# A change to a kernel

A Trainium2 kernel in raw Bass. Each change is traced through the code before it is run; then its result is given, and at the end why.

## The inputs

From the reference program:

~~~python
D_MODEL = 1024
BATCH = 1
SEQ = 512
DEPTH = 2
N_A_LAYERS = DEPTH // 2
N_B_LAYERS = DEPTH - N_A_LAYERS
EPS = 1e-6
CHUNK = 128
A_WIDTH = 2 * D_MODEL
A_GROUP_WIDTH = 256
A_GROUPS = A_WIDTH // A_GROUP_WIDTH
HEAD_DIM = 128
DILATED_GROUPS = ((128, 1), (512, 4), (2048, 16))
N_GROUPS = len(DILATED_GROUPS)
Q_HEADS_PER_GROUP = D_MODEL // HEAD_DIM
KV_HEADS_PER_GROUP = 2
Q_PER_KV = Q_HEADS_PER_GROUP // KV_HEADS_PER_GROUP
N_Q_HEADS = N_GROUPS * Q_HEADS_PER_GROUP
N_KV_HEADS = N_GROUPS * KV_HEADS_PER_GROUP
B_WIDTH = Q_HEADS_PER_GROUP * HEAD_DIM
BAND = 128
DEPTH_2 = 1
HEAD_DIM_2 = 64
FOX_HEADS = 8
DIFF_HEADS = 4
FOX_WIDTH = FOX_HEADS * HEAD_DIM_2
DIFF_WIDTH = DIFF_HEADS * 2 * HEAD_DIM_2
MIX_WIDTH = FOX_WIDTH + DIFF_WIDTH
IN_WIDTH = 3 * FOX_WIDTH + FOX_HEADS + 3 * DIFF_WIDTH
D_FF = ((8 * D_MODEL // 3 + 255) // 256) * 256
BLOCK_Q = 128
_drawn_inputs = setup_inputs
def setup_inputs(seed=0):
    out = dict(first_inputs(seed))
    for name, value in second_inputs(seed + 1).items():
        if name != "x":
            out[name + "_2"] = value
    return out
def setup_inputs(seed=0):
    import zlib
    import numpy as np
    out = dict(_drawn_inputs(seed))
    spreads = {}
    factors = {'a_ada_b': 8.0,
     'a_norm_g': 4.894,
     'a_sgu_g': 8.0,
     'a_b_spatial': 8.0,
     'kv_ada_b': 8.0,
     'kv_norm_g': 8.0,
     'k_norm_g': 8.0,
     'b_ada_b': 8.0,
     'b_norm_g': 8.0,
     'b_q_norm_g': 8.0,
     'ln1_g_2': 42.424,
     'ln2_g_2': 42.761,
     'b_f_2': 192.487,
     'fox_qk_g_2': 59.235,
     'diff_qk_g_2': 64.0,
     'diff_lam_2': 3.196,
     'diff_norm_g_2': 200.0}
    for name, (base, spread) in spreads.items():
        noise = np.random.default_rng([zlib.crc32(name.encode()), seed]).standard_normal(out[name].shape)
        drawn = base * np.exp(spread * noise) if base else spread * noise
        out[name] = __import__('jax').numpy.asarray(drawn.astype(out[name].dtype))
    for name, factor in factors.items():
        out[name] = (out[name] * factor).astype(out[name].dtype)
    return out
~~~

## The kernel

This version passes the check below. Parts that the changes do not touch are left out, as marked.

~~~python
import math
import numpy as np
import concourse.bass as bass
from concourse import mybir
from concourse.alu_op_type import AluOpType as ALU
F32 = mybir.dt.float32
F32R = mybir.dt.float32r
ACT = mybir.ActivationFunctionType
AX = mybir.AxisListType.X
P = 128
TOK = 512
TB = TOK // P
DM = 1024
KT = DM // P
# ... lines 15 to 32 left out
W_OUTB = W_B + 16
W_Q2 = W_OUTB + 4
W_OUT2 = W_Q2 + 12
# ... lines 36 to 113 left out
def program(nc, d):
# ... lines 115 to 128 left out
    h_hi = at("h_hi", [P, KT, TOK], off_h, F32R)
    h_lo = at("h_lo", [P, KT, TOK], off_h + 16 * KB, F32R)
    w_raw = [at(f"w_raw{s}", [P, 2048], take(8 * KB)) for s in range(2)]
# ... lines 132 to 146 left out
    wv_hi = [at(f"wv_hi{s}", [P, 2048], off_whi[s] - 64, F32R) for s in range(2)]
# ... lines 148 to 168 left out
    half_r = at("half_r", [P, P], take(4 * P), F32R)
# ... lines 170 to 276 left out
    G = [nc.alloc_psum_tensor(f"acc{n}", [P, TOK], F32) for n in range(4)]
# ... lines 278 to 289 left out
    w_loaded = [sem("w_loaded0"), sem("w_loaded1")]
# ... lines 291 to 298 left out
    hi_done, lo_done, lo_half_done = sem("hi_done"), sem("lo_done"), sem("lo_half_done")
    mm_done, acc_freed, v_gelu_done = sem("mm_done"), sem("acc_freed"), sem("v_gelu_done")
# ... lines 301 to 337 left out
    def norm2(t, mi):
        return N_2 + 4 * t + max(0, t - 1) + mi
# ... lines 340 to 345 left out
    V_CHUNKS = (*range(2, 8), *range(W_KV + 1, W_B, 2), *(W_Q2 + 3 * t + 2 for t in range(4)))
    def weights_at(u, par):
        if isinstance(u, int) and 2 * u + par in V_CHUNKS:
            return wv_hi[par], wv_lo[par]
# ... lines 350 to 352 left out
    def block_of(i, n):
        return w_raw[FAST[i][2] % 2][:, TOK * n:TOK * n + TOK]
# ... lines 355 to 374 left out
        before = sum(2 if kind == 2 else 1 for kind, qb in UNITS2[:u])
        return before, before % 2
    block = nc.Block()
    with block:
        @block.sync
        def _(sp):
            weights, ada_weights = d["weights"], d["ada"]
            def load(u, par, used=2048):
                src = weights[bass.ds(2 * u + par, 1), :, 0:used].rearrange("a p n -> p (a n)")
                sp.lower_ap_dma(src)
                ge(sp, lo_done, 2 * u + par - 3)
                sp.dma_start(w_raw[par][:, 0:used], src).then_inc(w_loaded[par], 16)
# ... lines 387 to 471 left out
            for w in range(W_KV + 2, W_KV + 6):
                load(*divmod(w, 2))
# ... lines 474 to 477 left out
            with sp.Fori(W_KV // 2 + 3, W_Q2 // 2) as u:
                for par in range(2):
                    load(u, par)
            with sp.Fori(W_Q2 // 2, W_GU1 // 2 + 3) as u:
                for par in range(2):
                    load(u, par)
            def tail_load(n):
# ... lines 485 to 487 left out
                if kind == "whole":
                    sp.wait_ge(lo_done, before - 1)
                else:
                    sp.wait_ge(part_lo_done, PART_AT[before, B22])
                sp.dma_start(w_raw[n % 2][:, 0:used], src).then_inc(w_loaded[n % 2], 16)
# ... lines 493 to 499 left out
        def _(pool):
# ... lines 501 to 512 left out
            nc.gpsimd.memset(half_r[:, :].bitcast(F32), 0.0).then_inc(half_zeroed, 1)
# ... lines 514 to 517 left out
            for e in range(2):
# ... lines 519 to 521 left out
                nc.gpsimd.memset(half_r[part, part].bitcast(F32), 1.0).then_inc(half_ready, 1)
# ... lines 523 to 543 left out
        def _(act):
            eps_col = eps_tile[:, :]
            def to_hi(u, par, used=2048):
                act.wait_ge(w_loaded[par], 16 * u)
                if not (isinstance(u, int) and 2 * u + par == 2):
                    act.wait_ge(mm_done, 4 * u + 2 * par - 2)
                nc.scalar.activation(weights_at(u, par)[0][:, 0:used], w_raw[par][:, 0:used], ACT.Copy).then_inc(hi_done, 1)
# ... lines 551 to 563 left out
            def h_round(e, shift, dilate, kts=range(KT), h=h_hi):
# ... lines 565 to 569 left out
            def shift_row(i, n):
                act.wait_ge(bias_done, i + 1)
                nc.scalar.activation(sh_row[:, 0:n * P], AD[0:2, 0:n * P], ACT.Copy).then_inc(sh_row_out, 1)
            def x_round(i, m, dilate=False):
                act.wait_ge(gs_done, (1, 3, 4)[i])
                if dilate:
                    nc.scalar.activation(four(h_hi[:, m, :]), dilated(x[:, m, :]), ACT.Identity, scale=gscale[:, m:m + 1]).then_inc(xghi_done, 1)
# ... lines 577 to 591 left out
            for kt in range(KT):
                if kt == KT - 1:
                    to_hi(1, 0)
# ... lines 595 to 599 left out
                nc.scalar.activation(h_hi[:, kt, :], h_full[:, kt, :], ACT.Copy).then_inc(hhi_done, 1)
            def v_chunk(u, par, first=False):
                n = 2 * u + par - W_V
                for hb in range(2):
                    act.wait_ge(mm_done, 4 * u + 2 * par + hb + 1)
# ... lines 605 to 619 left out
            to_hi(1, 1)
# ... lines 621 to 623 left out
            to_hi(2, 0)
            v_chunk(1, 0)
            v_chunk(1, 1)
            for u in range(2, W_UZ // 2):
                for par in range(2):
                    to_hi(*next_chunk(u, par))
# ... lines 630 to 639 left out
            def uz_pair(u):
                j = 2 * u - W_UZ
                for par in range(2):
                    to_hi(*next_chunk(u, par))
                    act.wait_ge(mm_done, 4 * u + 2 * par + 1)
                    ge(act, uz_done, j + par - 1)
                    nc.scalar.activation(gelu_u[par][:, :], G[2 * par][:, :], ACT.Gelu_apprx_tanh).then_inc(gelu_done, 1)
                    act.wait_ge(mm_done, 4 * u + 2 * par + 2)
# ... lines 648 to 650 left out
                    nc.scalar.activation(y_hi[:, j + par, :], mixed[par][:, :], ACT.Copy).then_inc(yhi_done, 1)
# ... lines 652 to 657 left out
            for m in range(KT):
                to_hi(*divmod(W_OUTA + m + 1, 2))
                if m == KT - 1:
                    to_hi(W_KV // 2, 1)
# ... lines 662 to 667 left out
            to_hi(W_KV // 2 + 1, 0)
            act.wait_ge(bias_ready, 1)
            for half in range(2):
                act.wait_ge(acc_freed, 2 * W_KV - 15 + half)
                square(pre[half], sq_hi_k[half], sq[half], w_shift[:, half:half + 1])
                if half == 0:
                    to_hi(W_KV // 2 + 1, 1)
            rstd_start(N_K, NB[:, :], P, True)
            rstd_start(N_K + 1, NB[:, :], P)
            for c in range(1, NKV // 2):
                u = W_KV // 2 + c
                for par in range(2):
                    tiles = (4 * c + 2 * par - 4, 4 * c + 2 * par - 3)
                    if (c, par) != (1, 0):
                        to_hi(*next_chunk(u, par))
                    if par == 0:
                        act.wait_ge(mm_done, 4 * u + 1)
# ... lines 685 to 687 left out
                    if par == 0:
                        act.wait_ge(mm_done, 4 * u + 2)
# ... lines 690 to 693 left out
            def head(n, p, mho, attend, project):
# ... lines 695 to 698 left out
                def z_start():
                    act.wait_ge(mm_done, 2 * w0)
# ... lines 701 to 704 left out
                    nc.scalar.activation(z_b[1 - p][:, :], G[1][:, :], ACT.Copy).then_inc(z_freed, 1)
# ... lines 706 to 711 left out
                                         accum_out=row_stat[:, 0, 1, 4 + c:5 + c]).then_inc(exp_done, 1)
                def joint_exp():
                    act.wait_ge(far_ready, m + 1)
                    nc.scalar.activation(row_part[:, :, :], row_far[:, :, :], ACT.Exp).then_inc(far_exp, 1)
                def turn_copy(m, c):
                    act.wait_ge(turn_done, 4 * m + c + 1)
                    ge(act, pv_done, 4 * m + c - 1)
                    width = P * len(TURNS[c])
                    nc.scalar.activation(p_t[c % 2][:, 0:width], (T0, T1)[c % 2][:, 0:width], ACT.Copy).then_inc(pt_act, 1)
                def squares(mi):
                    act.wait_ge(mm_done, 2 * w0 + mi + 1)
                    act.wait_ge(sum_done, k + mi)
                    square(G[mi % 2], sq_hi_q, sq[0])
                if mho is not None:
                    for c in (2, 3):
                        turn_copy(m - 1, c)
                if attend:
                    z_start()
                    exps(0)
                    exps(1)
                if project:
                    to_hi(u0, 1)
                else:
                    to_hi(*divmod(W_OUTB + 1, 2))
                if attend:
                    exps(2)
                    exps(3)
                if mho is not None:
                    out_round(n, p, mho)
                if project:
                    squares(0)
                    rstd_start(k, NB[:, :], P)
                if attend:
                    joint_exp()
                if project:
                    squares(1)
                    rstd_start(k + 1, NB[:, :], P)
                    to_hi(u0 + 1, 0)
                    squares(2)
                if attend:
                    for c in range(2 if project else 4):
                        turn_copy(m, c)
                if project:
                    rstd_start(k + 2, NB[:, :], P)
            def out_round(n, p, mho):
                act.wait_ge(head_out, n - 1)
                nc.scalar.activation(yb_hi[:, mho + 4 * p, :], yb[:, :], ACT.Copy).then_inc(ybhi_done, 1)
            head(0, 0, None, False, True)
            head(1, 1, None, True, True)
            head(2, 0, 0, True, True)
            with act.Fori(2, QH // 2) as i:
                head(2 * i - 1, 1, i - 2, True, True)
                head(2 * i, 0, i - 1, True, True)
            head(QH - 1, 1, QH // 2 - 2, True, True)
            head(QH, 0, QH // 2 - 1, True, False)
            out_round(QH + 1, 1, QH // 2 - 1)
            for c in range(4):
                if c < 3:
                    to_hi(*divmod(W_OUTB + c + 2, 2))
                else:
                    act.wait_ge(wf_zeroed, 1)
                    act.wait_ge(small_loaded, 64)
                    nc.scalar.activation(wf_two[:, :, 0:8], wf_raw[:, :, :], ACT.Copy).then_inc(wfhi_done, 1)
                for m in (2 * c, 2 * c + 1):
                    if m == KT - 1:
                        u, par = divmod(W_Q2 + 1, 2)
                        act.wait_ge(w_loaded[par], 16 * u)
                        act.wait_ge(mm_done, 4 * u + 2 * par - 2)
                        nc.scalar.activation(weights_at(u, par)[0][:, 0:1024], w_raw[par][:, 0:1024], ACT.Copy).then_inc(gate_hi_half, 1)
                    square_x(2, m, 2 * W_OUTB - 15 + m)
                    if m == KT - 1:
                        nc.scalar.activation(weights_at(u, par)[0][:, 1024:2048], w_raw[par][:, 1024:2048], ACT.Copy).then_inc(hi_done, 1)
                    x_round(1, m)
            rstd_start(N_X2, NB[:, :], DM, True)
            h_round(3, SHIFT_1, False, range(KT))
            act.wait_ge(bias_ready, 2)
            act.wait_ge(acc_freed, 2 * W_Q2 - 15)
            square(pre[2], sq_hi_2, sq[0], w_shift[:, 0:1])
            def head_square(mi, bank):
                k = norm2(0, mi)
# ... lines 792 to 798 stand in the diff
            nc.scalar.activation(gate_exp[:, :], gate_abs[:, :], ACT.Exp, scale=-1.0).then_inc(fgate_act, 1)
            rstd_start(norm2(0, 0), NB[:, :], 64, True)
            head_square(1, G[1])
            act.preload_act_table_set("natural_log")
            act.wait_ge(fgate_act, 2)
            nc.scalar.activation(gate_ln[:, :], gate_exp[:, :], ACT.Ln, bias=ones[0:8, 0:1]).then_inc(fgate_act, 1)
            act.preload_act_table_set("natural_log_exp_and_others")
            def turn2_copy(n):
                act.wait_ge(turn2_done, n + 1)
                width = (UNITS2[n % 12][1] + 1) * P
                nc.scalar.activation(pt_2[n % 3][:, 0:width], T0[:, 0:width], ACT.Copy).then_inc(pt2_done, 1)
            def fox_round(a):
                act.wait_ge(pv2_done, 12 * a + 12)
                nc.scalar.activation(m_hi[:, a, :], AD[:, :], ACT.Copy).then_inc(mhi_done, 1)
            def diff_square(a):
                k = norm_d(a)
                act.wait_ge(pv2_done, 12 * a + 10)
                act.wait_ge(sum_done, k)
                square(T1, sq_hi_2, sq[0])
            def diff_round(a):
                act.wait_ge(rstd_done, norm_d(a) + 1)
                nc.scalar.activation(m_hi[:, 4 + a, :], d_out[:, :], ACT.Copy).then_inc(mhi_done, 1)
            def spread_load():
                act.wait_ge(cum_stored, 16)
                for kind in range(2):
                    rows = cum_dram.rearrange("(a k) t -> k a t", k=2)[kind]
                    act.dma_start(c_rows[kind][:, :, :], rows.partition_broadcast(P)).then_inc(c_row_loaded, 16)
            rstd_start(norm2(0, 1), NB[:, :], 64)
            act.wait_ge(fgate_dve, 10)
            act.dma_start(cum_dram, cum[:, :]).then_inc(cum_stored, 16)
            head_square(2, G[2])
            spread_load()
            to_hi(*divmod(W_Q2 + 3, 2))
            rstd_start(norm2(0, 2), NB[:, :], 64)
            head_square(3, G[3])
            rstd_start(norm2(0, 3), NB[:, :], 64)
            for t in range(1, 5):
                w0 = W_Q2 + 3 * t
                a = t - 1
                project = t < 4
                for u in range(12):
                    n = 12 * a + u
                    if n >= 2:
                        turn2_copy(n - 2)
                    if a >= 1 and u == 0:
                        diff_square(a - 1)
                    if project and u == 8:
                        to_hi(*divmod(w0 + 3, 2))
                    kind, qb = UNITS2[u]
                    width = (qb + 1) * P
                    sets = 2 if kind == 2 else 1
                    act.wait_ge(s2_freed, 16 * a + s_reads(u)[0] + sets)
                    for e in range(sets):
                        ex = nc.scalar.activation(s_2[n % 3][:, e, 0:width], s_2[n % 3][:, e, 0:width], ACT.Exp, scale=-1.0,
                                                  bias=stat2[:, 0, n % 2, e:e + 1], accum_out=stat2[:, 1, n % 2, e:e + 1])
                    ex.then_inc(exp2_done, 1)
                    if a >= 1 and u == (3 if project else 2):
                        fox_round(a - 1)
                    if a >= 1 and u == (3 if project else 7):
                        diff_round(a - 1)
                    if t == 4 and u == 5:
                        to_hi(*divmod(W_OUT2 + 1, 2))
                    if project and u in (1, 3, 5, 7):
                        k = norm2(t, u // 2)
                        act.wait_ge(mm_done, 2 * w0 + u // 2 + 1)
                        act.wait_ge(sum_done, k)
                        square(G[u // 2 % 2], sq_hi_2, sq[0])
                    if project and u == 1:
                        to_hi(*divmod(w0 + 1, 2))
                    if a >= 1 and u == (0 if project else 1):
                        rstd_start(norm_d(a - 1), NB[:, :], P)
                    if project and u in (2, 4, 6, 8):
                        rstd_start(norm2(t, u // 2 - 1), NB[:, :], 64)
                    if project and u == 4:
                        to_hi(*divmod(w0 + 2, 2))
            turn2_copy(46)
            diff_square(3)
            turn2_copy(47)
            rstd_start(norm_d(3), NB[:, :], P)
            fox_round(3)
            diff_round(3)
            for c in range(4):
                if c < 3:
                    to_hi(*divmod(W_OUT2 + c + 2, 2))
                for m in (2 * c, 2 * c + 1):
                    if m == KT - 1:
                        to_hi(W_GU1 // 2, 1)
# ... lines 886 to 888 left out
            for kt in range(KT):
                act.wait_ge(hx_done, 8 * 4 + kt + 1)
                src, shift = hx[kt % 2][:, :], mods[:, SHIFT_2 + kt:SHIFT_2 + kt + 1]
                nc.scalar.activation(h_hi[:, kt, :], src, ACT.Identity, bias=shift).then_inc(hhi_done, 1)
# ... lines 893 to 896 left out
            def tail_hi(w, used=2048):
                n, par = ROW_OF["whole", w], w % 2
                act.wait_ge(w_loaded[par], 16 * (n // 2))
# ... lines 900 to 903 left out
                else:
                    act.wait_ge(mm_done, 2 * w - 2)
                done = 0
                if w in W_DOWN:
                    done = used // 2
                    nc.scalar.activation(w_hi[par][:, 0:done], w_raw[par][:, 0:done], ACT.Copy).then_inc(down_hi_half, 1)
                nc.scalar.activation(w_hi[par][:, done:used], w_raw[par][:, done:used], ACT.Copy).then_inc(hi_done, 1)
            def gu_round(q, f):
                act.wait_ge(gu_done, q + 1)
                nc.scalar.activation(gu_hi[:, f, :], gu[q % 2][:, :], ACT.Copy).then_inc(guhi_done, 1)
            def whole_silu(f):
                w = W_GU1 + f
                act.wait_ge(mm_done, 2 * w + 1)
                ge(act, gu_done, f - 1)
                nc.scalar.activation(silu_g[f % 2][:, :], G[2 * (w % 2)][:, :], ACT.Silu).then_inc(silu_done, 1)
            def form_round(n):
                k, t = FORMS[n]
                act.wait_ge(form_done, (3, 1, 2, 4)[n])
                nc.scalar.activation(quarter(f_hi, k, t), quarter(f_full, k, t), ACT.Copy).then_inc(form_hi_done, 1)
            def part_round(i, j):
                group, f, n = FAST[i]
                if j in PLAIN:
                    act.wait_ge(w_loaded[n % 2], 16 * (n // 2))
                else:
                    act.wait_ge(part_made, 3 * i + {P1: 1, T3: 1, T2: 2, T4: 3}[j])
                if i == FAST_OF[group][0]:
                    act.wait_ge(mm_done, 2 * W_DOWN[group] - (2 if j < 4 else 0))
                else:
                    act.wait_ge(product_done, PRODUCT_AT[i - 1, USED_BY[j]])
                nc.scalar.activation(slot_of(fast_hi, j), part_full(i, j), ACT.Copy).then_inc(part_hi_done, 1)
            def half_1_copy(i):
                act.wait_ge(product_done, PRODUCT_AT[i, 1])
                ge(act, gate_first_done, i - 1)
                nc.scalar.activation(half_1[i % 2][:, :], X_BANK[i % 2][:, 0:256], ACT.Copy).then_inc(half_1_out, 1)
            def half_2_copy(i):
                act.wait_ge(product_done, PRODUCT_AT[i, 6])
                ge(act, up_first_done, i - 1)
                nc.scalar.activation(half_2[i % 2][:, :], X_BANK[i % 2][:, 0:256], ACT.Copy).then_inc(half_2_out, 1)
            def half_5_copy(i):
                act.wait_ge(product_done, PRODUCT_AT[i, 5])
                ge(act, up_second_done, i - 1)
                nc.scalar.activation(half_5[i % 2][:, :], Y_BANK[i % 2][:, 0:256], ACT.Copy).then_inc(half_5_out, 1)
            def half_3_copy(i):
                act.wait_ge(product_done, PRODUCT_AT[i, 7])
                nc.scalar.activation(half_3[i % 2][:, :], X_BANK[i % 2][:, 0:256], ACT.Copy).then_inc(half_3_out, 1)
# ... lines 949 to 1006 left out
        def _(dve):
# ... lines 1008 to 1011 left out
            def to_lo(u, par, used=2048):
                dve.wait_ge(hi_done, 2 * u + par - 1)
                ge(dve, lo_done, 2 * u + par - 2)
                hi, lo = weights_at(u, par)
                nc.vector.tensor_tensor(lo[:, 0:used], w_raw[par][:, 0:used], f32(hi[:, 0:used]), ALU.subtract).then_inc(lo_done, 1)
            def to_lo_half(u, par, half):
                dve.wait_ge(hi_done, 2 * u + par - 1)
                dve.wait_ge(lo_done, 2 * u + par - 2)
                part = slice(1024 * half, 1024 * half + 1024)
                return nc.vector.tensor_tensor(w_lo[par][:, part], w_raw[par][:, part], f32(w_hi[par][:, part]), ALU.subtract)
# ... lines 1022 to 1079 left out
            def h_rest(e, kt, shift, dilate, h=(h_hi, h_lo)):
# ... lines 1081 to 1085 left out
            def h_split(e, shift, dilate, h=(h_hi, h_lo), full=False):
# ... lines 1087 to 1094 left out
            def x_rest(i, m, dilate=False):
                dve.wait_ge(xghi_done, 8 * i + m + 1)
                if dilate:
                    src, hi, lo = dilated(x[:, m, :]), four(f32(h_hi[:, m, :])), four(h_lo[:, m, :])
# ... lines 1099 to 1115 left out
            def rescale(n, acc, mm, dilate=False):
                dve.wait_ge(mm_done, mm)
# ... lines 1118 to 1121 left out
            def update_x(m, acc, gate, mm, n, dilate=False):
                dve.wait_ge(mm_done, mm)
# ... lines 1124 to 1155 left out
            for kt in range(KT):
                dve.wait_ge(hhi_done, kt + 1)
                nc.vector.tensor_tensor(h_lo[:, kt, :], h_full[:, kt, :], f32(h_hi[:, kt, :]), ALU.subtract).then_inc(hlo_done, 1)
# ... lines 1159 to 1219 left out
            for m in range(KT):
                u, par = divmod(W_OUTA + m, 2)
# ... lines 1222 to 1239 left out
            to_lo_half(W_KV // 2 + 1, 0, 1).then_inc(lo_done, 1)
# ... lines 1241 to 1249 left out
            for half in range(2):
                dve.wait_ge(mm_done, 2 * W_KV + 3 + half)
# ... lines 1252 to 1261 left out
            for c in range(1, NKV // 2):
# ... lines 1263 to 1283 left out
                for half in range(2):
                    dve.wait_ge(mm_done, 4 * u + 3 + half)
# ... lines 1286 to 1295 left out
            def head(n, p, mh, mho, attend, project):
# ... lines 1297 to 1429 left out
                else:
                    z_divide(0, 2)
                    to_lo(*divmod(W_OUTB + 1, 2))
# ... lines 1433 to 1448 left out
            for c in range(4):
# ... lines 1450 to 1461 left out
                if c < 3:
                    to_lo(*divmod(w + 2, 2))
            x_rest(1, KT - 2)
            u, par = divmod(W_Q2 + 1, 2)
            hi, lo = weights_at(u, par)
            dve.wait_ge(gate_hi_half, 1)
            ge(dve, lo_done, 2 * u + par - 2)
            nc.vector.tensor_tensor(lo[:, 0:1024], w_raw[par][:, 0:1024], f32(hi[:, 0:1024]), ALU.subtract)
            dve.wait_ge(hi_done, 2 * u + par - 1)
            nc.vector.tensor_tensor(lo[:, 1024:2048], w_raw[par][:, 1024:2048], f32(hi[:, 1024:2048]), ALU.subtract).then_inc(lo_done, 1)
# ... lines 1472 to 1475 left out
            rescale(2, G[0][:, :], 2 * W_Q2 + 1)
# ... lines 1477 to 1487 left out
            dve.wait_ge(acc_freed, 2 * W_Q2 - 15)
            shifted(qk[0][0][:, :], pre[2][:, :], w_shift[:, 0:1], gains[:, 1:2], 3)
            to_lo(*divmod(W_Q2 + 2, 2))
            scale_first(norm2(0, 0), qk[0][0][:, :], qk[0][0][:, :], 1.0)
            newton(norm2(0, 0), 64)
            square_rest(32, sq_hi_2, sq[0], sq_lo_2)
            scale_last(norm2(0, 0), qk[0][0][:, :])
# ... lines 1495 to 1520 left out
            def logits2(n):
                a, u = divmod(n, 12)
# ... lines 1523 to 1546 left out
            def weights2(n):
                a, u = divmod(n, 12)
# ... lines 1549 to 1563 left out
            def head_normed(mi, bank):
                scale_first(norm2(0, mi), qk[0][mi][:, :], bank[:, :], gains[:, 1 + mi:2 + mi]).then_inc(acc_freed, 1)
                newton(norm2(0, mi), 64)
                if mi == 2:
                    rest2(norm2(0, 3))
                scale_last(norm2(0, mi), qk[0][mi][:, :])
            def v2_copy(t, half):
                dve.wait_ge(mm_done, 2 * (W_Q2 + 3 * t) + half + 5)
# ... lines 1572 to 1574 left out
            rest2(norm2(0, 2))
            to_lo(*divmod(W_Q2 + 3, 2))
# ... lines 1577 to 1582 left out
            for t in range(1, 5):
                w0 = W_Q2 + 3 * t
                a = t - 1
                project = t < 4
                for u in range(13):
# ... lines 1588 to 1590 left out
                    if u < 12:
                        logits2(n)
                        if project and u in (4, 6, 8):
                            rest2(norm2(t, u // 2 - 1))
# ... lines 1595 to 1598 left out
                    if project and u == 2:
                        rest2(norm2(t, 0))
# ... lines 1601 to 1605 left out
                    if project and u in (2, 12):
                        to_lo(*divmod(w0 + (1 if u == 2 else 3), 2))
# ... lines 1608 to 1615 left out
                    if project and u in (3, 5, 7, 9):
                        mi = u // 2 - 1
                        kn, tile = norm2(t, mi), qk[t % 2][mi][:, :]
# ... lines 1619 to 1621 left out
                    if project and u == 6:
                        to_lo(*divmod(w0 + 2, 2))
# ... lines 1624 to 1627 left out
            to_lo_half(*divmod(W_OUT2 + 1, 2), 0).then_inc(lo_half_done, 1)
            weights2(47)
            to_lo_half(*divmod(W_OUT2 + 1, 2), 1).then_inc(lo_done, 1)
# ... lines 1631 to 1637 left out
            for c in range(4):
# ... lines 1639 to 1643 left out
                if c < 3:
                    to_lo(*divmod(w + 2, 2))
# ... lines 1646 to 1654 left out
            def gate_up_whole(f):
                w = W_GU1 + f
                dve.wait_ge(silu_done, f + 1)
                dve.wait_ge(mm_done, 2 * w + 2)
# ... lines 1659 to 1662 left out
            def tail_lo(w, used=2048):
                par, done = w % 2, 0
                if w in W_DOWN:
                    done = used // 2
                    dve.wait_ge(down_hi_half, W_DOWN.index(w) + 1)
                    nc.vector.tensor_tensor(w_lo[par][:, 0:done], w_raw[par][:, 0:done], f32(w_hi[par][:, 0:done]), ALU.subtract)\
                        .then_inc(down_lo_half, 1)
                dve.wait_ge(hi_done, w - 1)
                nc.vector.tensor_tensor(w_lo[par][:, done:used], w_raw[par][:, done:used], f32(w_hi[par][:, done:used]), ALU.subtract)\
                    .then_inc(lo_done, 1)
# ... lines 1673 to 1685 left out
            def two_sums(i):
                n = FAST[i][2]
                dve.wait_ge(w_loaded[n % 2], 16 * (n // 2))
                if i > 0:
                    dve.wait_ge(part_lo_done, PART_AT[i - 1, T3])
                pairs = w_raw[n % 2][:, 0:3 * TOK].rearrange("p (b n) -> p b n", b=3)
# ... lines 1692 to 1797 left out
        def _(pe):
# ... lines 1799 to 1807 left out
            def columns(out, par, half, kts, hi, lo_kt, pieces=None):
                n = 256 if kts <= KT else P
                wh = w_hi[par][:, 0:kts * n].rearrange("p (k n) -> p k n", k=kts)
                wl = w_lo[par][:, 0:kts * n].rearrange("p (k n) -> p k n", k=kts)
                for kt in pieces or range(kts):
                    a_hi, a_lo = wh[:, kt, P * half:P * half + P], wl[:, kt, P * half:P * half + P]
                    mm(out, a_hi, hi[:, kt, :], kt == 0, False)
                    mm(out, a_hi, lo_kt(kt), False, False)
                    last = mm(out, a_lo, hi[:, kt, :], False, kt == kts - 1)
                return last
            def h_lo_of(kt):
                return h_lo[:, kt, :]
            def rows(out, par, t, lo, n, pieces=range(KT), h=(h_hi, h_lo), w=(wv_hi, wv_lo)):
# ... lines 1821 to 1824 left out
            def chunk_ready(u, par):
                pe.wait_ge(lo_done, 2 * u + par - 1)
            def h_ready(e, kt):
                pe.wait_ge(hlo_done, 8 * e + kt + 1)
# ... lines 1829 to 1856 left out
            def raw_chunk(i, w, halves, hi, lo_kt, freed, k, norm, sq=sq):
                chunk_ready(*divmod(w, 2))
                for half in range(halves):
                    pe.wait_ge(acc_freed, freed + half)
                for kt in range(KT):
                    pe.wait_ge(xglo_done, 8 * i + kt + 1)
                    for half in range(halves):
                        last = columns(G[half][:, :], w % 2, half, KT, hi, lo_kt, (kt,))
                        if kt == KT - 1:
                            last.then_inc(mm_done, 1)
# ... lines 1867 to 1895 left out
            def v_pair(u, first=False):
                for par in range(2):
                    chunk_ready(u, par)
                    for hb in range(2):
# ... lines 1900 to 1906 left out
                        last.then_inc(mm_done, 1)
            pe.wait_ge(csil_ready, 2)
            for kt in range(KT):
# ... lines 1910 to 1912 left out
                for par in range(2):
                    for t in range(TB):
                        last = mm(FIRST_V[par][t][:, 0:256], h_full[:, kt, P * t:P * t + P], w_first[par][:, kt, :], kt == 0, kt == KT - 1)
                        if kt == KT - 1 and t % 2 == 1:
                            last.then_inc(mm_done, 1)
            def rows_late(out, par, t, n):
                wh = wv_hi[par][:, :].rearrange("p (k n) -> p k n", k=KT)
                wl = wv_lo[par][:, :].rearrange("p (k n) -> p k n", k=KT)
                s = slice(P * t, P * t + P)
                for kt in range(KT):
                    mm(out, h_hi[:, kt, s], wh[:, kt, 0:n], kt == 0, False)
                    mm(out, h_hi[:, kt, s], wl[:, kt, 0:n], False, False)
                for kt in range(KT):
                    h_ready(0, kt)
# ... lines 1927 to 1931 left out
            def uz_pair(u):
                jj = 2 * u - W_UZ
                for par in range(2):
# ... lines 1935 to 1940 left out
                    for half in range(2):
                        columns(G[2 * par + half][:, :], par, half, KT, h_hi, h_lo_of).then_inc(mm_done, 1)
# ... lines 1943 to 1951 left out
            def out_a(u, first=False):
                for par in range(2):
# ... lines 1954 to 1956 left out
                    for piece in (range(KT), range(KT, AT - 2), range(AT - 2, AT)):
                        if first and par == 0:
                            pe.wait_ge(ylo_done, piece[-1] + 1)
                        last = columns(G[2 * par][:, :], par, 0, AT, y_hi, lambda kt: y_lo[:, :, P * kt:P * kt + P], piece)
                    last.then_inc(mm_done, 2)
# ... lines 1962 to 1973 left out
            for c in range(NKV // 2):
                w = W_KV + 2 * c
                if c == 0:
                    raw_chunk(0, w, 2, h_hi, h_lo_of, 2 * w - 19, 1, N_X1, sq_a)
                else:
# ... lines 1979 to 1982 left out
                    for half in range(2):
                        pe.wait_ge(acc_freed, 2 * w + half - 19)
                        split_at = 2 if c == 1 else 4
                        columns(G[half][:, :], 0, half, KT, hk_hi, hk_lo_of, range(split_at))
                        if (c, half) == (1, 0):
                            k_squares(0, 0)
                            columns(G[half][:, :], 0, half, KT, hk_hi, hk_lo_of, range(split_at, 4))
# ... lines 1990 to 1995 left out
                        columns(G[half][:, :], 0, half, KT, hk_hi, hk_lo_of, range(split_at, KT)).then_inc(mm_done, 1)
                if c == 0:
                    chunk_ready(w // 2, 1)
                    for kt in range(KT):
                        h_ready(1, kt)
                        for t in range(TB):
                            last = rows(FIRST_KV[t][:, 0:256], 1, t, 0, 256, (kt,), (hk_hi, hk_lo))
                            if kt == KT - 1 and t % 2 == 1:
                                last.then_inc(mm_done, 1)
# ... lines 2005 to 2010 left out
                for half in range(2):
# ... lines 2012 to 2014 left out
                    last.then_inc(mm_done, 1)
                    if half == 0:
                        k_squares(c, 1)
            def head(n, p, attend, project, prior):
# ... lines 2019 to 2022 left out
                def piece(mi):
# ... lines 2024 to 2038 left out
                    for i, kts in enumerate(parts):
                        if first and mi == 0:
                            for kt in kts:
                                h_ready(2, kt)
                        last = columns(G[mi % 2][:, :], mi // 2, mi % 2, KT, h_hi, h_lo_of, kts)
# ... lines 2044 to 2051 left out
                    last.then_inc(mm_done, 1)
# ... lines 2053 to 2095 left out
                else:
                    early_output(1, (0, 4, 1, 5), 6)
                if not project:
                    early_output(1, (2,), 6)
                if attend:
                    turn(0)
                    turn(1)
                if project:
                    piece(3)
                else:
                    early_output(1, (6,), 6)
                if attend:
                    if prior:
                        pe.wait_ge(head_out, m)
                    values(m, q, 0)
                    values(m, q, 1)
                    turn(2)
                    turn(3)
                if not project:
                    early_output(1, (3,), 7)
                    early_output(0, (3,), 7)
            def values(m, q, c):
                if isinstance(m, int) and (m, c) == (0, 0):
                    pe.wait_ge(v_placed, 16 * 16)
                pe.wait_ge(pt_act, 4 * m + c + 1)
                for n, (tile, lo) in enumerate(TURNS[c]):
                    weights = p_t[c % 2][:, P * n:P * n + P]
                    if c < 2:
                        last = mm(natural(AD[:, :], tile), v_b[:, tile - 1 + lo // P, P * q:P * q + P], weights, (c, n) == (0, 0), False)
                    else:
                        g = lo // P - 1
                        last = mm(AD[:, P * tile:P * tile + P], v_b[:, tile, P * (2 * g + q):P * (2 * g + q + 1)], weights, False, (c, n) == (3, 3))
                last.then_inc(pv_done, 1)
            def yb_lo_of(kt):
                return yb_lo[:, kt, :]
            def early_output(half, kts, heads):
                chunk_ready(*divmod(W_OUTB, 2))
                if half == 0:
                    pe.wait_ge(acc_freed, 2 * W_OUTB - 17)
                else:
                    pe.wait_ge(z_freed, QH)
                pe.wait_ge(yblo_done, heads)
                columns(G[half][:, :], W_OUTB % 2, half, KT, yb_hi, yb_lo_of, kts)
            head(0, 0, False, True, False)
            head(1, 1, True, True, False)
            head(2, 0, True, True, True)
            with pe.Fori(2, QH // 2) as i:
                head(2 * i - 1, 1, True, True, True)
                head(2 * i, 0, True, True, True)
            head(QH - 1, 1, True, True, True)
            head(QH, 0, True, False, True)
            values(QH - 1, 1, 2)
            values(QH - 1, 1, 3)
            def output(w0, hi, lo_kt, lo_made, rest, early, between=None):
                late = tuple(kt for kt in range(KT) if kt not in early)
                for c, kts in ((1, early), *((0, (kt,)) for kt in rest), (1, late), (2, range(KT)), (3, range(KT))):
                    w = w0 + c
                    if between and c == 1 and kts is early:
                        pe.wait_ge(lo_half_done, 1)
                    else:
                        chunk_ready(*divmod(w, 2))
                    if c == 0:
                        pe.wait_ge(lo_made, KT - len(rest) + rest.index(kts[0]) + 1)
                    for half in range(2):
                        if c >= 2:
                            pe.wait_ge(acc_freed, 2 * w + half - 19)
                        if between and c == 1 and kts is early and half == 0:
                            columns(G[2 * (w % 2) + half][:, :], w % 2, half, KT, hi, lo_kt, kts[:2])
                            between()
                            chunk_ready(*divmod(w, 2))
                            last = columns(G[2 * (w % 2) + half][:, :], w % 2, half, KT, hi, lo_kt, kts[2:])
                        else:
                            last = columns(G[2 * (w % 2) + half][:, :], w % 2, half, KT, hi, lo_kt, kts)
                        if kts is not early and KT - 1 in kts:
                            last.then_inc(mm_done, 1)
            pe.wait_ge(s_freed, 4 * QH)
            output(W_OUTB, yb_hi, yb_lo_of, yblo_done, (7,), (0, 4))
            raw_chunk(1, W_Q2, 1, xg_hi, xg_lo_of, 2 * W_Q2 - 17, 2, N_X2)
            def head_squares(k, lhs):
# ... lines 2175 to 2184 stand in the diff
            def scores2(n):
                a, u = divmod(n, 12)
                kind, qb = UNITS2[u]
                if kind == 1 or (kind == 0 and qb < 2):
                    return
                before, first = s_reads(u)
                for e in range(2):
                    if 16 * a + before + e >= 2:
                        pe.wait_ge(s2_freed, 16 * a + before + e - 1)
                    if qb < 2:
                        score2(a, 0, qb, e, 256)
                    else:
                        score = score2(a, kind, qb, e, 0)
                        if kind == 0 or e == 1:
                            score.then_inc(qk2_done, 1)
                if qb < 2:
                    for e in range(2):
                        score = score2(a, 2, qb, e, 0)
                    score.then_inc(qk2_done, 3)
            def turn2(n):
                pe.wait_ge(p2_ready, n + 1)
                ge(pe, pt2_done, n)
                for b in range(UNITS2[n % 12][1] + 1):
                    turned = nc.tensor.transpose(T0[:, P * b:P * b + P], s_2[n % 3][:, 0, P * b:P * b + P], ident)
                turned.then_inc(turn2_done, 1)
            def values2(n):
                a, u = divmod(n, 12)
                kind, qb = UNITS2[u]
                if kind == 0:
                    return
                pe.wait_ge(pt2_done, n + 1)
                if u == 2:
                    ge(pe, mlo_done, 2 * a - 1)
                if u == 0:
                    pe.wait_ge(acc_freed, 2 * (W_Q2 + 3 * a) - 10)
                    if a > 0:
                        pe.wait_ge(diff_freed, a)
                q = slice(P * qb, P * qb + P)
                for b in range(qb + 1):
                    s = slice(P * b, P * b + P)
                    if kind == 2:
                        last = mm(T1[:, q], v_2[a % 2][:, b, P:2 * P], pt_2[n % 3][:, s], b == 0, b == qb)
                    else:
                        for e in range(2):
                            half = slice(64 * e, 64 * e + 64)
                            last = mm(AD[half, q], v_2[a % 2][:, b, half], pt_2[(n - 1 + e) % 3][:, s], b == 0, b == qb)
# ... lines 2231 to 2243 stand in the diff
                for tb in range(2):
                    if (mi, tb) == (5, 0):
                        rows(G[1][:, 0:256], W_Q2 % 2, 2, 0, 256, range(4))
                        head_squares(norm2(0, 3), half_r)
                        last = rows(G[1][:, 0:256], W_Q2 % 2, 2, 0, 256, range(4, KT))
                    else:
                        last = rows(G[mi % 2][:, 256 * tb:256 * tb + 256], W_Q2 % 2, 2 * (mi - 4) + tb, 0, 256)
                    if (mi, tb) == (4, 0):
                        head_squares(norm2(0, 2), half_r)
                last.then_inc(mm_done, 1)
            def early_out2(u, second=False):
                i = u + (u > 1) + (u > 4) - (u > 8)
                if second:
                    i += 1
                elif u in (8, 11):
                    return
                kt, half = (0, 4, 1, 5, 2, 6)[i // 2], i % 2
                if u < 2 and not second:
                    pe.wait_ge(lo_done, W_OUT2 - 1)
                    pe.wait_ge(acc_freed, 2 * W_OUT2 + half - 17)
                pe.wait_ge(mlo_done, {2: 5, 6: 6}.get(kt, 4))
                columns(G[half][:, :], W_OUT2 % 2, half, KT, m_hi, m_lo_of, (kt,))
            for t in range(1, 5):
                w0 = W_Q2 + 3 * t
                a = t - 1
                project = t < 4
                for u in range(12):
                    n = 12 * a + u
                    if u == 0:
                        pe.wait_ge(acc_freed, 2 * w0 - 18)
                        pe.wait_ge(rstd_done, norm2(a, 3) + 1)
                    if 3 < n <= 36 and u % 3 == 0:
                        values2(n - 4)
                    if project or u < 2:
                        scores2(n)
                    if n >= 2:
                        turn2(n - 2)
                    if not project and u in (2, 5, 6, 8, 9):
                        scores2(n + 1)
                    if n >= 3 and not (project and u % 3 == 2):
                        values2(n - 3)
                    if not project and u == 3:
                        scores2(n + 1)
                    if project:
                        mi, w = u // 2, w0 + u // 4
                        par = w % 2
                        if u % 4 == 0:
                            pe.wait_ge(lo_done, w - 1)
                        if u == 10 or (u % 2 == 0 and mi < 5):
                            pe.wait_ge(acc_freed, 2 * w0 + mi - 17)
                        for part in range(2):
                            if mi < 4:
                                kt0 = 4 * (u % 2) + 2 * part
                                last = columns(G[mi % 2][:, :], par, mi % 2, KT, h_hi, h_lo_of, (kt0, kt0 + 1))
                            else:
                                last = rows(G[mi % 2][:, 256 * (u % 2):256 * (u % 2) + 256], par, u - 8, 0, 256, range(4 * part, 4 * part + 4))
                        if u % 2 == 1:
                            last.then_inc(mm_done, 1)
                        if u in (2, 4, 6, 8):
                            head_squares(norm2(t, u // 2 - 1), half_r)
                    if t == 4:
                        early_out2(u)
                    if a >= 1 and u == (0 if project else 1):
                        head_squares(norm_d(a - 1), ones_r)
                    if t == 4 and u in (1, 4):
                        early_out2(u, True)
            turn2(46)
            values2(45)
            turn2(47)
            def last_values():
                head_squares(norm_d(3), ones_r)
                values2(47)
            pe.wait_ge(s2_freed, 64)
            output(W_OUT2, m_hi, m_lo_of, mlo_done, (3, 7), (0, 1, 4, 5), last_values)
            def gu_lo_of(kt):
                return gu_lo[:, kt, :]
            raw_chunk(2, W_GU1, 2, xg_hi, xg_lo_of, 2 * W_GU1 - 19, 3, N_X3)
            chunk_ready(W_GU1 // 2, 1)
            for half in range(2):
                pe.wait_ge(acc_freed, 2 * W_GU1 + half - 17)
            for kt in range(KT):
                h_ready(4, kt)
                for half in range(2):
                    last = columns(G[2 + half][:, :], 1, half, KT, h_hi, h_lo_of, (kt,))
                    if kt == KT - 1:
                        last.then_inc(mm_done, 1)
                if kt == 0:
                    shift_turn(2, 2)
            for f in range(2, FF_GROUPS[0][2]):
                w = W_GU1 + f
                chunk_ready(*divmod(w, 2))
                for half in range(2):
# ... lines 2336 to 2339 left out
                    columns(G[2 * (w % 2) + half][:, :], w % 2, half, KT, h_hi, h_lo_of).then_inc(mm_done, 1)
# ... lines 2341 to 2353 left out
            def fast_1(i):
                ge(pe, silu_second, i - 1)
                product(i, B11, x_bank(i), (h_hi, h_lo), 0, 0, True, True)
            def fast_2(i):
                if i >= 2:
                    pe.wait_ge(gate_first_done, i - 1)
                product(i, B21, Z_BANK[i % 2][:, 0:256], (h_hi, h_lo), 1, 0, True, True)
# ... lines 2361 to 2364 left out
            def fast_4(i):
                pe.wait_ge(half_3_out, i + 1)
                product(i, T4, x_bank(i), (h_hi, h_lo), 1, 1, False, True)
# ... lines 2368 to 2380 left out
            for group, (first, count, whole) in enumerate(FF_GROUPS):
# ... lines 2382 to 2403 left out
                for c in range(4):
                    w = W_DOWN[group] + c
                    if c == 0:
                        pe.wait_ge(gate_first_done, chunks[-1] + 1)
                        pe.wait_ge(gulo_done, done - 1)
                        for piece in (range(count // 2), range(count // 2, count - 1), (count - 1,)):
                            if piece[0] == 0:
                                pe.wait_ge(down_lo_half, group + 1)
                            elif piece[-1] == count - 2:
                                chunk_ready(*divmod(w, 2))
                            else:
                                pe.wait_ge(gulo_done, done)
                            for half in range(2):
                                last = columns(G[half][:, :], 0, half, count, gu_hi, gu_lo_of, piece)
                                if piece[-1] == count - 1:
                                    last.then_inc(mm_done, 1)
                    else:
                        chunk_ready(*divmod(w, 2))
                        for half in range(2):
                            if c > 1:
                                pe.wait_ge(acc_freed, 2 * w + half - 25)
                            columns(G[2 * (w % 2) + half][:, :], w % 2, half, count, gu_hi, gu_lo_of).then_inc(mm_done, 1)
# ... lines 2426 to 2486 left out
    arrays.update(weights=weights, ada=np.stack(ada[FIRST_MODS:]), ada_first=ada_first, vecs=np.concatenate(rows, axis=0).T, tiles=tiles, blocks=blocks,
                  x=src["x"][0].T.reshape(KT, P, TOK).transpose(1, 0, 2),
                  spatial=src["a_w_spatial"][0].transpose(2, 0, 1), forget=w_in_2[:, :, 1536:1544])
# ... lines 2490 to 2500 left out
~~~

## The check

Each version is built for the chip and then run in the instruction-level simulator with its race detector on. The run must end, and the outputs must be finite and agree with the reference within bounds. A version can fail by a data race, a semaphore race, a deadlock, NaN or inf, wrong values, a read of memory that it has not written, or a refusal by the build. The simulator fills memory that was never written with NaN and refuses most reads of bytes that still belong to an earlier tile.

## Change 1, to the kernel above

~~~diff
--- before.py
+++ after.py
@@ -792,7 +792,10 @@
                 act.wait_ge(mm_done, 2 * W_Q2 + mi + 1)
                 act.wait_ge(sum_done, k)
                 square(bank, sq_hi_2, sq[0])
-            to_hi(*divmod(W_Q2 + 2, 2))
+            u, par = divmod(W_Q2 + 2, 2)
+            act.wait_ge(w_loaded[par], 16 * u)
+            act.wait_ge(mm_done, 2 * W_Q2 + 1)
+            nc.scalar.activation(wv_hi[par][:, :], w_raw[par][:, :], ACT.Copy).then_inc(hi_done, 1)
             act.wait_ge(fgate_dve, 7)
             nc.scalar.activation(gate_abs[:, :], gate_x[:, :], ACT.Abs, bias=gate_bias[:, :]).then_inc(fgate_act, 1)
             act.wait_ge(fgate_act, 1)
@@ -2175,10 +2178,14 @@
                 sum_squares(k, k - N_2 + 31, lhs, sq_hi_2, sq_lo_2)
             pe.wait_ge(half_ready, 2)
             pe.wait_ge(acc_freed, 2 * W_Q2 - 16)
+            pe.wait_ge(lo_done, W_Q2)
             for kt in range(KT):
                 h_ready(3, kt)
-                last = columns(G[1][:, :], W_Q2 % 2, 1, KT, h_hi, h_lo_of, (kt,))
-            last.then_inc(mm_done, 1)
+                for mi in (1, 2):
+                    last = columns(G[mi][:, :], (W_Q2 + mi // 2) % 2, mi % 2, KT, h_hi, h_lo_of, (kt,))
+                    if kt == KT - 1:
+                        last.then_inc(mm_done, 1)
+            head_squares(norm2(0, 0), half_r)
             def score2(a, kind, qb, e, lo):
                 half, width = slice(64 * e, 64 * e + 64), (qb + 1) * P
                 return mm(G[2 + e][:, lo:lo + width], qk[a % 2][kind][half, P * qb:P * qb + P], qk[a % 2][kind + 1][half, 0:width], True, True)
@@ -2231,13 +2238,11 @@
                 last.then_inc(pv2_done, 1 if kind == 2 else 2)
             def m_lo_of(kt):
                 return m_lo[:, kt, :]
-            for mi in (2, 3):
-                pe.wait_ge(lo_done, W_Q2)
-                for kt in range(KT):
-                    last = columns(G[mi][:, :], (W_Q2 + 1) % 2, mi % 2, KT, h_hi, h_lo_of, (kt,))
-                    if kt == mi + 1:
-                        head_squares(norm2(0, mi - 2), half_r)
-                last.then_inc(mm_done, 1)
+            for kt in range(KT):
+                last = columns(G[3][:, :], (W_Q2 + 1) % 2, 1, KT, h_hi, h_lo_of, (kt,))
+                if kt == 5:
+                    head_squares(norm2(0, 1), half_r)
+            last.then_inc(mm_done, 1)
             pe.wait_ge(lo_done, W_Q2 + 1)
             for mi in (4, 5):
                 pe.wait_ge(acc_freed, 2 * W_Q2 + mi - 19)
~~~

### Trace

1. Hunks in order.
 - ACT: `to_hi(*divmod(W_Q2 + 2, 2))` becomes explicit lines: same `w_loaded` wait, `act.wait_ge(mm_done, 2 * W_Q2 + 1)`, an ACT copy of `w_raw[par]` into `wv_hi[par]`, and `hi_done` +1.
 - PE, first: a new `lo_done` wait of `W_Q2`; tiles mi=1 and mi=2 are interleaved per kt into G[1] and G[2], each adding 1 to `mm_done`; `head_squares(norm2(0, 0), half_r)` follows the loop.
 - PE, second: the loop over mi=2,3 shrinks to mi=3 into G[3], with `head_squares(norm2(0, 1), half_r)` at kt 5 instead of kt 4. Its `lo_done` wait has moved up.

2. ACT operands. `V_CHUNKS` holds `W_Q2 + 3 * t + 2`; t=0 gives W_Q2+2, so `weights_at` would have returned `wv_hi[par]` as well. The destination is therefore unchanged, and an SBUF-to-SBUF ACT copy into F32R matches the form in `to_hi`. The load wait `16 * u` is the same number. `hi_done` still rises by one.

3. The `mm_done` threshold. In `to_hi` it is `4 * u + 2 * par - 2`, which is 2w-2 for chunk w. For w = W_Q2+2 that is 2*W_Q2+2. The new value is 2*W_Q2+1, one lower. What do the counts mean? `head_square` waits `2 * W_Q2 + mi + 1` for tile mi, and `rescale(2, G[0][:, :], 2 * W_Q2 + 1)` reads mi=0. So 2*W_Q2+1 means that only mi=0 has finished; mi=1 finishes at 2*W_Q2+2.

4. Who reads the old weights? In the new PE loop, mi=1 calls `columns(G[1], (W_Q2 + 0) % 2, 1, ...)`, since 1 // 2 = 0. `columns` reads `w_hi[par]` and `w_lo[par]` with par = W_Q2 % 2. For half 1 it takes `wh[:, kt, 128:256]` of each 256-column block, so the reads run through columns 128..255 at kt 0, up to 1920..2047 at kt 7. The ACT copy's par is (W_Q2+2) % 2, the same parity. Is `wv_hi[par]` the same memory? It is placed at `off_whi[s] - 64`, with 2048 floats, 8192 bytes, covering off-64 to off+8128. The line that places `w_hi` is left out, but the offset's name, and `to_hi` making chunk w wait for chunk w-2 whichever of the two names it uses, put `w_hi[s]` in that same slot with a 64-byte shift. Every mi=1 weight block but the last few columns falls in the overwritten range.

5. Can another wait order the copy after mi=1? ACT's earlier waits are checked in turn.
 - `act.wait_ge(acc_freed, 2 * W_Q2 - 15)`: chunk w half b is freed at 2w+b-15 (from `raw_chunk`'s and `output`'s waits), so this is the release of W_Q2 half 0, mi=0's G[0], by `rescale`. It implies mm_done 2*W_Q2+1 only.
 - `act.wait_ge(bias_ready, 2)`: its producer is left out, but this wait stands before the pre[2] square and mi=0's result handling; nothing printed ties it to mi=1.
 - `w_loaded[par]` at 16*u: SP's `load` waits `lo_done` at 2u+par-3 = W_Q2-1, meaning the low part of chunk W_Q2 is made. That is DVE's write, not PE's read.
 - The square of `pre[2]` is the input of `head_squares(norm2(0, 0))`, which PE issues after mi=1, so it cannot lend an order from mi=1 to ACT either.
 None of these covers mi=1's reads.

6. Run it. PE finishes mi=0, `mm_done` = 2*W_Q2+1. It passes `half_ready`, `acc_freed` 2*W_Q2-16 and `lo_done` W_Q2, then starts kt 0: three matmuls for mi=1, three for mi=2, and so on: 48 matmuls of 512 columns before the loop ends, with mi=1's increment only in kt 7. Meanwhile DVE does `rescale`, `acc_freed` reaches 2*W_Q2-15, ACT squares `pre[2]`, and its wait of 2*W_Q2+1 is already met. It writes `wv_hi[par]` while PE may still have kt 1..7 of mi=1 to read. The interleaving doubles the time over which mi=1 reads. The Trainium skill's overview says the engines run in parallel and only semaphores order them, so nothing stands between the write and the reads.

7. The low half follows. DVE's `to_lo(*divmod(W_Q2 + 2, 2))` waits `hi_done` W_Q2+1 and `lo_done` W_Q2, neither of which comes from PE's mi=1. It writes `wv_lo[par]`; with the former threshold it was ordered through ACT's wait, and it loses that order now. The line placing `wv_lo` is left out, so this one is secondary.

8. PSUM banks of the moved tiles. G[2] and G[3] were last used by chunk W_Q2-1; its halves are freed at 2*W_Q2-17 and 2*W_Q2-16, and PE waits for 2*W_Q2-16. G[1] was freed at 2*W_Q2-18. Two groups open at once sit in separate banks, so one's first matmul does not clear the other's bits. This part holds.

9. Weights for mi=2: `(W_Q2 + 1) % 2`, half 0. The added `lo_done` W_Q2 is chunk W_Q2+1's w-1, its readiness. DVE makes that low part with `gate_hi_half` and `hi_done`, both incremented by ACT in the c=3 loop, before anything that waits on these PE tiles. mi=3 later inherits that wait.

10. Deadlock question. `head_squares(norm2(0, 0))` needs DVE's `square_rest(32, ...)`, behind `to_lo(W_Q2+2)`, behind ACT's copy, behind mm_done 2*W_Q2+1. All are produced before PE blocks there. ACT's `rstd_start(norm2(0, 0))` then gets its sum; `head_square(1, G[1])` gets 2*W_Q2+2; the square it makes feeds the kt 5 call in mi=3. `head_square(2, G[2])` gets 2*W_Q2+3 already. No cycle shows. Increments total three for mi 1..3 as formerly.

11. Weighing. The sequence of counts and banks is sound; the one weakened threshold lets ACT overwrite chunk W_Q2's high weights while mi=1 streams them. That pair is unordered on every schedule, so the race detector should report it before any value comparison; wrong values would be the later symptom. The forecast is a data race on `w_hi`/`wv_hi` of parity W_Q2 % 2.

Verdict before the run: it fails with a data race (chance of passing: 4 in 100).

### Result

The version failed with a data race.

~~~text
RaceCondition: Single-core race (core 0)
WRITE(wv_hi0_63) without proper synchronization with prior op READ(w_hi0_59) which is PE instruction #3786, but this WRITE is only synchronized with PE instructions through #3782.
Prior Instruction I-9821 :  PE Matmult out=[dt.float32@acc1_set:[[512, 128], [1, 512]]] in=[dt.float32r@h_lo_51_set:[[4096, 128], [1, 512]], dt.float32r@w_hi0_59_set+128:[[2048, 128], [1, 128]]] start_tensor_calc=False stop_tensor_calc=False tile_size=(128, 128) tile_position=(0, 0) 
Current Instruction I-2045 : ACT Activation wait:S[mm_done]>=117 out=[dt.float32r@wv_hi0_63_set:[[2048, 128], [1, 2048]]] in=[dt.float32@w_raw0_52_set:[[2048, 128], [1, 2048]], 0, 1, 0] func=ActivationFunctionType.Copy  update:S[hi_done]++1
~~~

## Trying a fix

Steps 3 to 6 found this: the wait for 117 is `2 * W_Q2 + 1` with `W_Q2` 58. PE #3786 reads `w_hi0` from +128, half 1, past the ordered #3782. The copy needs the increment of mi=1, count 118; that orders `to_lo` too.

~~~diff
--- before.py
+++ after.py
@@ -795,5 +795,5 @@
             u, par = divmod(W_Q2 + 2, 2)
             act.wait_ge(w_loaded[par], 16 * u)
-            act.wait_ge(mm_done, 2 * W_Q2 + 1)
+            act.wait_ge(mm_done, 2 * W_Q2 + 2)
             nc.scalar.activation(wv_hi[par][:, :], w_raw[par][:, :], ACT.Copy).then_inc(hi_done, 1)
             act.wait_ge(fgate_dve, 7)
~~~

Count 118 comes with the last mi=1 matmul at kt 7, after every read of chunk W_Q2's half 1, and is `to_hi`'s own threshold. PE issues it before `head_squares(norm2(0, 0), half_r)`, so the later ACT copy and DVE square cannot block it. The new `lo_done` wait of `W_Q2` rests on earlier ACT and DVE work. The interleaved tiles keep separate banks. The remaining risk is an ordering in left-out lines that the race hid; a pass is likely. Chance of passing: 93 in 100.

The patched version passed the check.

The run confirms the cause and the forecast: the wait for 118 orders the copy behind mi=1 and ends the race in the simulator; the patched version was not run on a chip. This cures the fault, adding no order beyond `to_hi`'s own threshold. It gives up the copy's overlap with mi=1; the interleaving and the moved `head_squares` calls stay. They passed together, and no run tested either alone. The printed code shows no second place to mend.

## Why change 1 failed

The rule that decides the case is in the Trainium skill's architecture page: engines run in parallel, only semaphores order them, and unsynchronised access to the same memory is a real hazard. Before the change, `to_hi(*divmod(W_Q2 + 2, 2))` protected these lines with its wait for `4 * u + 2 * par - 2`. An increment on the last matmul covers the earlier ones too, since the skill's TensorE page has matmuls complete in program order. A chip could multiply by chunk 60's weights; not run.

The trace in hindsight. The verdict was right. Steps 3 to 6 decided it. Step 10 has one false link: `head_squares` passes `k - N_2 + 31`, which is 31 for norm2(0, 0) and 32 for norm2(0, 1), and `square_rest(32, ...)` stands after `newton(norm2(0, 0), 64)`, so it serves norm2(0, 1). The low half of the square for norm2(0, 0) must be made in left-out lines, and the printed code does not put it behind `to_lo` of chunk W_Q2+2. The verdict does not rest on that link. Step 4 took the placement of `w_hi` from the offset's name; the message confirms that the slots overlap. Step 5's dismissal of `bias_ready` rested on left-out lines, and the result settles that too. Step 7's second hazard, DVE's write of `wv_lo`, was not reported; the patched version restores its order through the same ACT wait. It also keeps the interleaved mi=1 and mi=2, the early `lo_done` wait and the `head_squares` call after the loop, so its pass supports steps 8 and 9 and step 10's finding of no deadlock in the simulator.

To carry over. When matmul tiles are reordered and a buffer-reuse threshold is edited, work out which tile posts each count, and order the new write after the last tile that reads the old buffer, by that tile's count or by another wait that implies it, even where the write goes under another name.
